# Residual additions of the output projection and of the feed-forward down projection moved from the vector engine to accumulating DMAs

A Trainium2 kernel in Tile, reviewed for correctness before it was run.

## The reference

~~~python
import math
import jax, jax.numpy as jnp
from jax import lax
import numpy as np
D_MODEL = 2048
BATCH = 1
SEQ = 512
DEPTH = 1
HEAD_DIM = 64
A_Q_HEADS = 16
A_KV_HEADS = 4
A_GROUP = A_Q_HEADS // A_KV_HEADS
WINDOW = 128
B_HEADS = 16
BLOCK = 128
D_FF = ((8 * D_MODEL // 3 + 255) // 256) * 256
EPS = 1e-6
A_Q_W = A_Q_HEADS * HEAD_DIM
A_KV_W = A_KV_HEADS * HEAD_DIM
B_W = B_HEADS * HEAD_DIM
IN_SPLITS = (A_Q_W, A_KV_W, A_KV_W, B_W, B_W, B_W, D_MODEL, D_MODEL)
IN_WIDTH = sum(IN_SPLITS)
IN_OFFSETS = tuple(int(o) for o in np.cumsum(IN_SPLITS)[:-1])
kernel_name = "hybrid_swa_sink_stickbreaking_gated"
def rmsnorm(x, g):
    xf = x.astype(jnp.float32)
    inv = lax.rsqrt(jnp.mean(xf * xf, axis=-1, keepdims=True) + EPS)
    return (xf * inv * g.astype(jnp.float32)).astype(x.dtype)
def alibi_slopes(n_heads):
    h = jnp.arange(1, n_heads + 1, dtype=jnp.float32)
    return jnp.exp2(-8.0 * h / n_heads)
def sliding_window_attention(q, k, v, sinks):
    B, S = q.shape[0], q.shape[1]
    nb = S // BLOCK
    qb = q.reshape(B, nb, BLOCK, A_KV_HEADS, A_GROUP, HEAD_DIM)
    kb = k.reshape(B, nb, BLOCK, A_KV_HEADS, HEAD_DIM)
    vb = v.reshape(B, nb, BLOCK, A_KV_HEADS, HEAD_DIM)
    pad_k = jnp.zeros_like(kb[:, :1])
    pad_v = jnp.zeros_like(vb[:, :1])
    kk = jnp.concatenate([jnp.concatenate([pad_k, kb[:, :-1]], axis=1), kb], axis=2)
    vv = jnp.concatenate([jnp.concatenate([pad_v, vb[:, :-1]], axis=1), vb], axis=2)
    scale = 1.0 / math.sqrt(HEAD_DIM)
    s = jnp.einsum('bnqhgd,bnkhd->bnhgqk', qb, kk).astype(jnp.float32) * scale
    qi = jnp.arange(BLOCK)[:, None]
    ki = jnp.arange(2 * BLOCK)[None, :]
    dist = (BLOCK + qi - ki)
    blk = jnp.arange(nb)[:, None, None]
    valid = (dist >= 0) & (dist < WINDOW)
    valid = valid[None] & ((blk > 0) | (ki[None] >= BLOCK))
    slopes = alibi_slopes(A_Q_HEADS).reshape(A_KV_HEADS, A_GROUP)
    s = s - slopes[:, :, None, None] * dist.astype(jnp.float32)[None, None]
    s = jnp.where(valid[None, :, None, None], s, -jnp.inf)
    sink = sinks.astype(jnp.float32).reshape(A_KV_HEADS, A_GROUP)[None, None, :, :, None, None]
    sink = jnp.broadcast_to(sink, s.shape[:-1] + (1,))
    p = jax.nn.softmax(jnp.concatenate([s, sink], axis=-1), axis=-1)[..., :-1]
    o = jnp.einsum('bnhgqk,bnkhd->bnqhgd', p.astype(v.dtype), vv)
    return o.reshape(B, S, A_Q_W)
def stick_breaking_attention(q, k, v):
    B, S = q.shape[0], q.shape[1]
    nb = S // BLOCK
    scale = 1.0 / math.sqrt(HEAD_DIM)
    qb = q.reshape(B, nb, BLOCK, B_HEADS, HEAD_DIM).transpose(1, 0, 2, 3, 4)
    kpos = jnp.arange(S)
    def one_block(args):
        qblk, i = args
        z = jnp.einsum('bqhd,bkhd->bhqk', qblk, k).astype(jnp.float32) * scale
        tpos = i * BLOCK + jnp.arange(BLOCK)
        causal = kpos[None, :] < tpos[:, None]
        log_beta = jax.nn.log_sigmoid(z)
        log_fail = jnp.where(causal, jax.nn.log_sigmoid(-z), 0.0)
        suffix = lax.cumsum(log_fail, axis=3, reverse=True) - log_fail
        a = jnp.where(causal, jnp.exp(log_beta + suffix), 0.0)
        return jnp.einsum('bhqk,bkhd->bqhd', a.astype(v.dtype), v)
    o = lax.map(one_block, (qb, jnp.arange(nb)))
    return o.transpose(1, 0, 2, 3, 4).reshape(B, S, B_W)
def swiglu(h, w_in, w_down):
    gu = h @ w_in
    gate, up = jnp.split(gu, 2, axis=-1)
    return (jax.nn.silu(gate) * up) @ w_down
def setup_inputs(seed: int = 0) -> dict:
    key = jax.random.key(seed)
    ks = jax.random.split(key, 12)
    f32 = jnp.float32
    def w(k, shape, fan_in):
        return jax.random.normal(k, shape, f32) * (fan_in ** -0.5)
    def gain(k, shape):
        return 1.0 + 0.02 * jax.random.normal(k, shape, f32)
    return {
        "x": jax.random.normal(ks[0], (BATCH, SEQ, D_MODEL), f32),
        "norm_mix_g": gain(ks[1], (DEPTH, D_MODEL)),
        "w_in": w(ks[2], (DEPTH, D_MODEL, IN_WIDTH), D_MODEL),
        "sink_logits": 0.5 * jax.random.normal(ks[3], (DEPTH, A_Q_HEADS), f32),
        "w_branch_a": w(ks[4], (DEPTH, A_Q_W, D_MODEL), A_Q_W),
        "w_branch_b": w(ks[5], (DEPTH, B_W, D_MODEL), B_W),
        "w_out": w(ks[6], (DEPTH, D_MODEL, D_MODEL), D_MODEL),
        "norm_ffn_g": gain(ks[7], (DEPTH, D_MODEL)),
        "w_ffn_in": w(ks[8], (DEPTH, D_MODEL, 2 * D_FF), D_MODEL),
        "w_ffn_down": w(ks[9], (DEPTH, D_FF, D_MODEL), D_FF),
        "norm_final_g": gain(ks[10], (D_MODEL,)),
    }
def reference(x, norm_mix_g, w_in, sink_logits, w_branch_a, w_branch_b, w_out,
              norm_ffn_g, w_ffn_in, w_ffn_down, norm_final_g):
    B, S, _ = x.shape
    for layer in range(DEPTH):
        h = rmsnorm(x, norm_mix_g[layer])
        proj = h @ w_in[layer]
        qa, ka, va, qb, kb, vb, ga, gb = jnp.split(proj, IN_OFFSETS, axis=-1)
        ya = sliding_window_attention(
            qa.reshape(B, S, A_Q_HEADS, HEAD_DIM),
            ka.reshape(B, S, A_KV_HEADS, HEAD_DIM),
            va.reshape(B, S, A_KV_HEADS, HEAD_DIM),
            sink_logits[layer]) @ w_branch_a[layer]
        yb = stick_breaking_attention(
            qb.reshape(B, S, B_HEADS, HEAD_DIM),
            kb.reshape(B, S, B_HEADS, HEAD_DIM),
            vb.reshape(B, S, B_HEADS, HEAD_DIM)) @ w_branch_b[layer]
        merged = jax.nn.sigmoid(ga) * ya + jax.nn.sigmoid(gb) * yb
        x = x + merged @ w_out[layer]
        x = x + swiglu(rmsnorm(x, norm_ffn_g[layer]), w_ffn_in[layer], w_ffn_down[layer])
    return rmsnorm(x, norm_final_g)
_drawn_inputs = setup_inputs
def setup_inputs(seed=0):
    import zlib
    import numpy as np
    out = dict(_drawn_inputs(seed))
    spreads = {}
    factors = {'norm_mix_g': 5.139, 'sink_logits': 16.011, 'norm_ffn_g': 4.046, 'norm_final_g': 8.205}
    for name, (base, spread) in spreads.items():
        noise = np.random.default_rng([zlib.crc32(name.encode()), seed]).standard_normal(out[name].shape)
        drawn = base * np.exp(spread * noise) if base else spread * noise
        out[name] = __import__('jax').numpy.asarray(drawn.astype(out[name].dtype))
    for name, factor in factors.items():
        out[name] = (out[name] * factor).astype(out[name].dtype)
    return out
~~~

## The kernel before

This version passed the check below.

~~~python
from collections import deque
from contextlib import ExitStack
import concourse.bass as bass
import concourse.tile as tile
from concourse import mybir
from concourse.masks import make_identity
from concourse._compat import with_exitstack
F32 = mybir.dt.float32
F32R = mybir.dt.float32r
I32 = mybir.dt.int32
AF = mybir.ActivationFunctionType
ALU = mybir.AluOpType
AX = mybir.AxisListType
P = 128
T = 512
NT = T // P
D = 2048
KD = D // P
HD = 64
NHA = 16
NKV = 4
NHB = 16
DFF = 5632
KF = DFF // P
EPS = 1e-6
SCALE = 0.125
FAR = 3.0e38
GC = 256
O_QA = 0
O_KA = 1024
O_VA = 1280
O_QB = 1536
O_KB = 2560
O_VB = 3584
O_GA = 4608
O_GB = 6656
FF_PARTS = (8, 8, 8, 10, 10)
@with_exitstack
def kernel_body(
    ctx: ExitStack,
    tc: tile.TileContext,
    x: bass.AP,
    norm_mix_g: bass.AP,
    w_in: bass.AP,
    sink_logits: bass.AP,
    w_branch_a: bass.AP,
    w_branch_b: bass.AP,
    w_out: bass.AP,
    norm_ffn_g: bass.AP,
    w_ffn_in: bass.AP,
    w_ffn_down: bass.AP,
    norm_final_g: bass.AP,
    out: bass.AP,
):
    nc = tc.nc
    x, out = x[0], out[0]
    w_in, w_ba, w_bb, w_o = w_in[0], w_branch_a[0], w_branch_b[0], w_out[0]
    w_fi, w_fd = w_ffn_in[0], w_ffn_down[0]
    cp = ctx.enter_context(tc.tile_pool(name="cp", bufs=1))
    wp = ctx.enter_context(tc.tile_pool(name="wp", bufs=3))
    tp = ctx.enter_context(tc.tile_pool(name="tp", bufs=79))
    ps = ctx.enter_context(tc.tile_pool(name="ps", bufs=4, space=bass.MemoryType.PSUM))
    dp = ctx.enter_context(tc.tile_pool(name="dp", bufs=1, space=bass.MemoryType.DRAM))
    serial = [0]
    def uid(s):
        serial[0] += 1
        return f"{s}_{serial[0]}"
    def slot(s, dt=F32, w=T):
        return tp.tile([P, w], dt, tag="t", name=uid(s))
    def small(s, w, dt=F32, bufs=2):
        return cp.tile([P, w], dt, tag=s, name=uid(s), bufs=bufs)
    def const(s, w, dt=F32):
        return cp.tile([P, w], dt, tag=s, name=s)
    def bank(tag):
        return ps.tile([P, T], F32, tag=tag, name=uid(tag))
    def f(ap):
        return ap.bitcast(F32)
    mm = nc.tensor.matmul
    def transpose(o, i):
        mm(o, lhsT=i, rhs=ident, is_transpose=True, start=True, stop=True)
    ident = const("ident", P)
    make_identity(nc, ident)
    ones = const("ones", P)
    nc.vector.memset(ones, 1.0)
    def load_after(s, src, after):
        t = slot(s)
        nc.vector.tensor_copy(t[:, :1], after[:, :1])
        nc.sync.dma_start(out=t, in_=src)
        return t
    class Weights:
        AHEAD = 2
        def __init__(self):
            self.todo = deque()
            self.ready = deque()
        def add(self, w, k0, nk, c0, ncol):
            self.todo.append((w, k0, nk, c0, ncol))
        def split(self):
            w, k0, nk, c0, ncol = self.todo.popleft()
            raw = wp.tile([P, 1024], F32, tag="raw", name=uid("raw"))
            hi = wp.tile([P, 1024], F32R, tag="whi", name=uid("whi"))
            lo = wp.tile([P, 1024], F32R, tag="wlo", name=uid("wlo"))
            n = nk * ncol
            nc.sync.dma_start(
                out=raw[:, :n].rearrange("p (k c) -> p k c", k=nk),
                in_=w[k0 * P : (k0 + nk) * P, c0 : c0 + ncol].rearrange("(k p) c -> p k c", p=P),
            )
            nc.scalar.copy(hi[:, :n], raw[:, :n])
            nc.vector.tensor_tensor(out=lo[:, :n], in0=raw[:, :n], in1=f(hi[:, :n]), op=ALU.subtract)
            self.ready.append(
                (
                    hi[:, :n].rearrange("p (k c) -> p k c", k=nk),
                    lo[:, :n].rearrange("p (k c) -> p k c", k=nk),
                    nk,
                )
            )
        def next(self):
            while self.todo and len(self.ready) <= self.AHEAD:
                self.split()
            return self.ready.popleft()
    W = Weights()
    def plan_cols(w, nk, c0):
        for k in range(0, nk, 4):
            W.add(w, k, 4, c0, GC)
    def plan_rows(w, k0, nk, n):
        for k in range(0, nk, 2):
            W.add(w, k0 + k, 2, n * T, T)
    gates_at = {("a", 0): 1, ("a", 1): 1, ("a", 2): 1, ("a", 3): 1, ("b", 0): 2, ("b", 1): 2, ("b", 2): 3, ("b", 3): 5}
    order_in, ng = [O_KA, O_VA], 0
    for mixer, g in gates_at:
        order_in += [o + GC * g for o in ((O_QA,) if mixer == "a" else (O_VB, O_QB, O_KB))]
        for _ in range(gates_at[mixer, g]):
            order_in.append(O_GA + GC * ng)
            ng += 1
    assert ng == 16 and O_GB == O_GA + 8 * GC
    for k, n in ((0, 2), (2, 2), (4, 4), (8, 4), (12, 4)):
        W.add(w_in, k, n, order_in[0], GC)
    for c0 in order_in[1:]:
        plan_cols(w_in, KD, c0)
    for g in range(8):
        plan_cols(w_ba, 8, g * GC)
        plan_cols(w_bb, 8, g * GC)
    for n in range(4):
        plan_rows(w_o, 0, KD, n)
    f0 = 0
    for p, nf in enumerate(FF_PARTS):
        for g in range(nf // 2):
            plan_cols(w_fi, KD, (f0 + 2 * g) * P)
            plan_cols(w_fi, KD, DFF + (f0 + 2 * g) * P)
        for n in range(4 if p < len(FF_PARTS) - 1 else 3):
            plan_rows(w_fd, f0, nf, n)
        f0 += nf
    pieces = deque()
    step = [0]
    pace = [1.0, 0.0]
    def gap():
        step[0] += 1
        pace[1] = min(pace[1] + pace[0], 2.0)
        if pieces and pieces[0][0] <= step[0] and pace[1] >= 1.0:
            pace[1] -= 1.0
            pieces.popleft()[1]()
    def later(fn, delay=3):
        pieces.append((step[0] + delay, fn))
    def features(nk, hi, lo, banks):
        k = 0
        while k < nk:
            wh, wl, n = W.next()
            for kk in range(n):
                for m, b in enumerate(banks):
                    c = slice(m * P, (m + 1) * P)
                    mm(b, lhsT=wh[:, kk, c], rhs=hi[k], start=(k == 0), stop=False)
                    mm(b, lhsT=wh[:, kk, c], rhs=lo[k], start=False, stop=False)
                    mm(b, lhsT=wl[:, kk, c], rhs=hi[k], start=False, stop=(k == nk - 1))
                k += 1
                gap()
    def tokens(nk, hi, lo, banks):
        k = 0
        while k < nk:
            wh, wl, n = W.next()
            for kk in range(n):
                for t in range(NT):
                    o = banks[t // 2][:, (t % 2) * GC : (t % 2 + 1) * GC]
                    c = slice(t * P, (t + 1) * P)
                    first, last = k == 0 and t % 2 == 0, k == nk - 1 and t % 2 == 1
                    mm(o, lhsT=hi[k][:, c], rhs=wh[:, kk, :], start=first, stop=False)
                    mm(o, lhsT=hi[k][:, c], rhs=wl[:, kk, :], start=False, stop=False)
                    mm(o, lhsT=lo[k][:, c], rhs=wh[:, kk, :], start=False, stop=last)
                k += 1
                gap()
    def rsqrt_mean(o, ssum, w, tmp):
        v, r, q = tmp
        nc.vector.tensor_scalar(out=v, in0=ssum, scalar1=1.0 / D, scalar2=EPS, op0=ALU.mult, op1=ALU.add)
        nc.scalar.activation(out=r, in_=v, func=AF.Sqrt)
        nc.vector.reciprocal(q, r)
        nc.vector.tensor_tensor(out=r, in0=q, in1=v, op=ALU.mult)
        nc.vector.scalar_tensor_tensor(out=r, in0=r, scalar=-0.5, in1=q, op0=ALU.mult, op1=ALU.mult)
        nc.vector.scalar_tensor_tensor(out=o, in0=r, scalar=1.5, in1=q, op0=ALU.add, op1=ALU.mult)
    def along_rows(col):
        b = bank("at")
        for t in range(NT):
            diag = slot("diag", w=P)
            nc.vector.tensor_scalar(out=diag, in0=ident, scalar1=col[:, t : t + 1], scalar2=None, op0=ALU.mult)
            mm(b[:, t * P : (t + 1) * P], lhsT=ones, rhs=diag, start=True, stop=True)
        return b
    upper = []
    def split_features(b, g):
        hi, lo = slot("fh", F32R), slot("fl", F32R)
        upper.append(nc.scalar.activation(out=hi, in_=b, func=AF.Copy, scale=g))
        nc.vector.scalar_tensor_tensor(out=lo, in0=b, scalar=g, in1=f(hi), op0=ALU.mult, op1=ALU.subtract)
        return hi, lo
    gcol = const("gcol", 2 * KD)
    grow = slot("grow", w=P)
    nc.scalar.dma_start(out=grow[:KD], in_=norm_mix_g[0].rearrange("(k p) -> k p", p=P))
    nc.scalar.dma_start(out=grow[KD : 2 * KD], in_=norm_ffn_g[0].rearrange("(k p) -> k p", p=P))
    sink = const("sink", NHA)
    nc.scalar.dma_start(out=sink, in_=sink_logits[0].partition_broadcast(P))
    XP = [(0, 256), (256, 256), (512, 512), (1024, 512), (1536, 512)]
    xs = {}
    def load_x(c):
        c0, n = XP[c]
        m = T // n
        for t in range(0, NT, m):
            s = slot("x").rearrange("p (t c) -> p t c", t=m)
            nc.sync.dma_start(
                out=s, in_=x[t * P : (t + m) * P, c0 : c0 + n].rearrange("(t p) c -> p t c", p=P)
            )
            for j in range(m):
                xs[c, t + j] = s[:, j]
    load_x(0)
    W.split()
    load_x(1)
    gb = bank("at")
    mm(gb[:, : 2 * KD], lhsT=grow[: 2 * KD], rhs=ident[: 2 * KD, : 2 * KD], is_transpose=True, start=True, stop=True)
    nc.vector.tensor_copy(gcol, gb[:, : 2 * KD])
    hh, hl = [None] * KD, [None] * KD
    ss = const("ss", NT * len(XP))
    def load_h(k):
        c = max(i for i, (c0, n) in enumerate(XP) if c0 <= k * P)
        j = k - XP[c][0] // P
        b = bank("at")
        for t in range(NT):
            transpose(b[:, t * P : (t + 1) * P], xs[c, t][:, j * P : (j + 1) * P])
        hh[k], hl[k] = split_features(b, gcol[:, k : k + 1])
    def squares(c):
        for t in range(NT):
            j = len(XP) * t + c
            nc.scalar.activation(out=xs[c, t], in_=xs[c, t], func=AF.Square, accum_out=ss[:, j : j + 1])
    kb = [bank("mm") for _ in range(2)]
    load_h(0)
    W.split()
    load_x(2)
    load_h(1)
    for c in range(len(XP)):
        if c + 3 < len(XP):
            load_x(c + 3)
        wh, wl, nk = W.next()
        for kk in range(nk):
            k = XP[c][0] // P + kk
            if k + 2 < KD:
                load_h(k + 2)
            for m in range(2):
                cc = slice(m * P, (m + 1) * P)
                mm(kb[m], lhsT=wh[:, kk, cc], rhs=hh[k], start=(k == 0), stop=False)
                mm(kb[m], lhsT=wh[:, kk, cc], rhs=hl[k], start=False, stop=False)
                mm(kb[m], lhsT=wl[:, kk, cc], rhs=hh[k], start=False, stop=(k == KD - 1))
    for c in range(len(XP)):
        with tc.issue_after(upper[min(KD - 1, XP[c][0] // P + 6)].ins):
            squares(c)
    dist = []
    for b, base in enumerate((0, P)):
        df = const(f"dist{b}", 2 * P)
        di = df.bitcast(I32)
        nc.gpsimd.iota(di, pattern=[[-1, 2 * P]], base=base, channel_multiplier=1)
        nc.vector.tensor_copy(df, di)
        nc.gpsimd.affine_select(
            out=df, in_=df, pattern=[[-1, 2 * P]], compare_op=ALU.is_ge, fill=FAR, base=base, channel_multiplier=1
        )
        nc.gpsimd.affine_select(
            out=df, in_=df, pattern=[[1, 2 * P]], compare_op=ALU.is_gt, fill=FAR, base=P - base, channel_multiplier=-1
        )
        dist.append(df)
    ssum = const("ssum", NT)
    nc.vector.tensor_reduce(out=ssum, in_=ss.rearrange("p (t c) -> p t c", t=NT), axis=AX.X, op=ALU.add)
    inv_tok = const("inv_tok", NT)
    rsqrt_mean(inv_tok, ssum, NT, [small(s, NT) for s in ("rv", "rr", "rq")])
    ib = along_rows(inv_tok)
    inv_bc, invq_bc = const("inv_bc", T), const("invq_bc", T)
    nc.scalar.copy(inv_bc, ib)
    nc.scalar.activation(out=invq_bc, in_=ib, func=AF.Copy, scale=SCALE)
    LOW, HIGH = slice(0, HD), slice(HD, P)
    def scaled(b, by):
        v = slot("v")
        nc.vector.tensor_tensor(out=v, in0=b, in1=by, op=ALU.mult)
        return v
    def split_q(b):
        v = scaled(b, invq_bc)
        res = []
        for me, other in ((LOW, HIGH), (HIGH, LOW)):
            s = slot("q", F32R)
            nc.scalar.copy(s[me], v[me])
            nc.vector.tensor_tensor(out=s[other], in0=v[me], in1=f(s[me]), op=ALU.subtract)
            res.append(s)
        return res
    def split_k(b):
        v = scaled(b, inv_bc)
        res, low = [], slot("kl", F32R)
        for me, other in ((LOW, HIGH), (HIGH, LOW)):
            s = slot("kh", F32R)
            nc.scalar.copy(s[me], v[me])
            nc.vector.tensor_copy(s[other], v[me])
            nc.vector.tensor_tensor(out=low[me], in0=v[me], in1=f(s[me]), op=ALU.subtract)
            res.append(s)
        return res, low
    def split_v(banks):
        res = []
        for t in range(NT):
            b = banks[t // 2][:, (t % 2) * GC : (t % 2 + 1) * GC]
            b3 = b.rearrange("p (h e) -> p h e", e=HD)
            s = slot("vv", F32R)
            s3 = s.rearrange("p (h e) -> p h e", e=P)
            inv = inv_tok[:, t : t + 1]
            nc.scalar.activation(out=s3[:, :, :HD], in_=b3, func=AF.Copy, scale=inv)
            nc.vector.scalar_tensor_tensor(
                out=s3[:, :, HD:], in0=b3, scalar=inv, in1=f(s3[:, :, :HD]), op0=ALU.mult, op1=ALU.subtract
            )
            res.append(s)
        return res
    def halves_to(o, b, tmp, cols):
        nc.vector.tensor_tensor(out=o, in0=b[LOW, cols], in1=tmp[LOW, cols], op=ALU.add)
    gate_d = [dp.tile([P, T], F32, tag=f"gate{m}", name=f"gate{m}") for m in range(2 * KD)]
    gate_no = [0]
    def gates(n):
        for _ in range(n):
            g = gate_no[0]
            gate_no[0] += 1
            if g == 15:
                split_mixed(gate_tile[0])
            gbk = [bank("mm") for _ in range(2)]
            features(KD, hh, hl, gbk)
            for m in range(2):
                v = scaled(gbk[m], inv_bc)
                nc.scalar.dma_start(out=gate_d[2 * g + m], in_=v)
            gate_tile[0] = v
    gate_tile = [None]
    yh, yl = [None] * 16, [None] * 16
    def split_mixed(v):
        assert not pieces
        rows = [load_after("yr", y_d[k], v) for k in range(5)]
        for k in range(16):
            if k + 5 < 16:
                rows.append(load_after("yr", y_d[k + 5], v))
            yh[k], yl[k] = slot("yh", F32R), slot("yl", F32R)
            nc.scalar.copy(yh[k], rows[k])
            nc.vector.tensor_tensor(out=yl[k], in0=rows[k], in1=f(yh[k]), op=ALU.subtract)
    y_d = [dp.tile([P, T], F32, tag=f"y{k}", name=f"y{k}") for k in range(16)]
    kah, kal = [], []
    for m in range(2):
        v = scaled(kb[m], inv_bc)
        for me, other in ((LOW, HIGH), (HIGH, LOW)):
            a, b = slot("kah", F32R), slot("kal", F32R)
            nc.scalar.copy(a[me], v[me])
            nc.scalar.copy(a[other], v[me])
            nc.vector.tensor_tensor(out=b[me], in0=v[me], in1=f(a[me]), op=ALU.subtract)
            nc.vector.tensor_tensor(out=b[other], in0=v[me], in1=f(a[me]), op=ALU.subtract)
            kah.append(a)
            kal.append(b)
    vbanks = [bank("mm") for _ in range(2)]
    tokens(KD, hh, hl, vbanks)
    va = split_v(vbanks)
    Q = P // 4
    def unblock(z, n, share):
        t = slot("turned")
        z4 = z[:, : n * P].rearrange("p (n c q) -> p n c q", n=n, c=4)
        t4 = t[:, : n * P].rearrange("p (n r q) -> p n r q", n=n, r=4)
        for i in range(16):
            r, c = i // 4, i % 4
            copy = nc.scalar.copy if (i + 1) * share // 16 > i * share // 16 else nc.vector.tensor_copy
            copy(t4[c * Q : (c + 1) * Q, :, r], z4[r * Q : (r + 1) * Q, :, c])
        return t
    def split_turned(z, n, hi, lo, share):
        t = unblock(z, n, share)[:, : n * P]
        nc.scalar.copy(hi, t)
        nc.vector.tensor_tensor(out=lo, in0=t, in1=f(hi), op=ALU.subtract)
    def unit_a(g, i, q, y):
        st = {}
        k0 = max(0, i - 1) * P
        tiles = [i] if i == 0 else [i - 1, i]
        def scores():
            s = [slot("s"), slot("s")]
            mx, nm, rs, es = [small(n, 4, bufs=3) for n in ("mx", "nm", "rs", "es")]
            for j in range(2):
                b = bank("at")
                for h in range(2):
                    o = b[:, h * 2 * P : (h + 1) * 2 * P]
                    qs = q[2 * j + h][:, i * P : (i + 1) * P]
                    mm(o, lhsT=qs, rhs=kah[g][:, k0 : k0 + 2 * P], start=True, stop=False)
                    mm(o, lhsT=qs, rhs=kal[g][:, k0 : k0 + 2 * P], start=False, stop=True)
                for h in range(2):
                    o = slice(h * 2 * P, (h + 1) * 2 * P)
                    slope = 2.0 ** (-8.0 * (4 * g + 2 * j + h + 1) / NHA)
                    nc.vector.scalar_tensor_tensor(
                        out=s[j][:, o], in0=dist[min(i, 1)], scalar=-slope, in1=b[:, o], op0=ALU.mult, op1=ALU.add
                    )
                nc.vector.tensor_reduce(
                    out=mx[:, 2 * j : 2 * j + 2], in_=s[j].rearrange("p (h k) -> p h k", h=2), axis=AX.X, op=ALU.max
                )
            sk = sink[:, 4 * g : 4 * g + 4]
            nc.vector.tensor_tensor(out=mx, in0=mx, in1=sk, op=ALU.max)
            nc.vector.tensor_scalar(out=nm, in0=mx, scalar1=-1.0, scalar2=None, op0=ALU.mult)
            nc.vector.tensor_tensor(out=es, in0=sk, in1=mx, op=ALU.subtract)
            nc.scalar.activation(out=es, in_=es, func=AF.Exp)
            for h in range(4):
                o = s[h // 2][:, (h % 2) * 2 * P : (h % 2 + 1) * 2 * P]
                nc.scalar.activation(
                    out=o, in_=o, func=AF.Exp, bias=nm[:, h : h + 1], accum_out=rs[:, h : h + 1]
                )
            nc.vector.tensor_tensor(out=rs, in0=rs, in1=es, op=ALU.add)
            nc.vector.reciprocal(es, rs)
            for h in range(4):
                o = s[h // 2][:, (h % 2) * 2 * P : (h % 2 + 1) * 2 * P]
                nc.vector.tensor_scalar(out=o, in0=o, scalar1=es[:, h : h + 1], scalar2=None, op0=ALU.mult)
            st["s"] = s
        def turn(j):
            z = slot("z")
            for m in range(2):
                a = st["s"][m].rearrange("p (h k) -> p h k", h=2)[:, :, j * P : (j + 1) * P]
                nc.vector.transpose(z[:, m * 2 * P : (m + 1) * 2 * P].rearrange("p (h k) -> p h k", h=2), a)
            ph, pl = slot("ph", F32R), slot("pl", F32R)
            split_turned(z, NT, ph, pl, 10)
            st["p", j] = (ph, pl)
        def values():
            b = bank("at")
            n = len(tiles)
            for j, t in enumerate(tiles):
                vv = va[t][:, g * P : (g + 1) * P]
                ph, pl = st["p", j]
                mm(b, lhsT=vv, rhs=ph, start=(j == 0), stop=False)
                mm(b, lhsT=vv, rhs=pl, start=False, stop=(j == n - 1))
            tmp = slot("tmp")
            nc.scalar.copy(tmp[LOW], b[HIGH])
            for h in range(4):
                halves_to(y[h // 2][(LOW, HIGH)[h % 2], i * P : (i + 1) * P], b, tmp, slice(h * P, (h + 1) * P))
            if i == NT - 1:
                for j in range(2):
                    nc.scalar.dma_start(out=y_d[2 * g + j], in_=y[j])
        return scores, [lambda j=j: turn(j) for j in range(len(tiles))], values
    history = []
    def push_a(unit):
        history.append(unit)
        n = len(history) - 1
        if unit is not None:
            later(unit[0])
        if n >= 2 and history[n - 2] is not None:
            for fn in history[n - 2][1]:
                later(fn)
        if n >= 3 and history[n - 3] is not None:
            later(history[n - 3][2])
    for g in range(4):
        qb = [bank("mm") for _ in range(2)]
        features(KD, hh, hl, qb)
        q = split_q(qb[0]) + split_q(qb[1])
        y = [None, None]
        def lazy(g=g, q=q, y=y):
            for i in range(NT):
                u = unit_a(g, i, q, y)
                if i == 0:
                    first = u[2]
                    def start(first=first, y=y):
                        y[0], y[1] = slot("ya"), slot("ya")
                        first()
                    u = (u[0], u[1], start)
                push_a(u)
        lazy()
        pace[0] = 0.36
        gates(gates_at["a", g])
    for _ in range(3):
        push_a(None)
    def strictly_before(ap, fill):
        nc.gpsimd.affine_select(
            out=ap, in_=ap, pattern=[[-1, P]], compare_op=ALU.is_gt, fill=fill, base=0, channel_multiplier=1
        )
    zero = slot("zero", w=P)
    nc.gpsimd.memset(zero, 0.0)
    corner = [[const(f"corner{e}{j}", 2 * P, F32R) for j in range(2)] for e in range(2)]
    for pair in corner:
        for c in pair:
            nc.vector.tensor_copy(c[:, :P], zero)
    def head_b(h, q, kh, kl, part, v, y):
        st = {}
        def scores(i):
            n = (i + 1) * P
            w = max(n, 2 * P)
            b = bank("at")
            qs = q[:, i * P : (i + 1) * P]
            mm(b[:, :w], lhsT=qs, rhs=kh[:, :w], start=True, stop=False)
            mm(b[:, :w], lhsT=qs[part], rhs=kl[part, :w], start=False, stop=True)
            if i == 3:
                a = slot("a")[:, :n]
            elif i == 2:
                st["a02"] = slot("a")
                a = st["a02"][:, P:]
            elif i == 1:
                a = slot("a")[:, :n]
            else:
                a = st["a02"][:, :P]
            fl = slot("fl")[:, :n]
            nc.scalar.activation(out=fl, in_=b[:, :n], func=AF.Sigmoid, scale=-1.0)
            strictly_before(fl[:, n - P :], 1.0)
            nc.scalar.activation(out=a, in_=b[:, :n], func=AF.Sigmoid)
            strictly_before(a[:, n - P :], 0.0)
            nc.vector.tensor_tensor_scan(fl[:, ::-1], fl[:, ::-1], fl[:, ::-1], 1.0, ALU.mult, ALU.bypass)
            nc.vector.tensor_tensor(out=a[:, : n - 1], in0=a[:, : n - 1], in1=fl[:, 1:n], op=ALU.mult)
            st["a", i] = a
        def turn(j):
            w = (NT - j) * P
            z = slot("z")
            for i in range(j, NT):
                nc.vector.transpose(z[:, (i - j) * P : (i - j + 1) * P], st["a", i][:, j * P : (j + 1) * P])
            if j == NT - 1:
                th, tl = corner[h % 2]
                oh, ol = th[:, P:], tl[:, P:]
            else:
                th, tl = slot("ath", F32R)[:, :w], slot("atl", F32R)[:, :w]
                oh, ol = th, tl
            split_turned(z, NT - j, oh, ol, 8)
            st["t", j] = (th, tl)
        def values():
            b = bank("at")
            c = h % 4
            vv = [v[j][:, c * P : (c + 1) * P] for j in range(NT)]
            mm(b, lhsT=vv[0], rhs=st["t", 0][0], start=True, stop=False)
            for j in (1, 2, 3):
                for t in st["t", j]:
                    mm(b[:, min(j, 2) * P :], lhsT=vv[j], rhs=t, start=False, stop=False)
            mm(b, lhsT=vv[0], rhs=st["t", 0][1], start=False, stop=True)
            tmp = slot("tmp")
            nc.scalar.copy(tmp[LOW], b[HIGH])
            if h % 2 == 0:
                y[0] = slot("yb")
            halves_to(y[0][(LOW, HIGH)[h % 2]], b, tmp, slice(0, T))
            if h % 2 == 1:
                nc.scalar.dma_start(out=y_d[8 + h // 2], in_=y[0])
        return scores, turn, values
    heads = []
    pace_b = 0.45
    def push_b(head):
        heads.append(head)
        n = len(heads) - 1
        for i in (3, 2, 1, 0):
            if head is not None:
                later(lambda i=i: head[0](i))
            if n >= 1 and heads[n - 1] is not None:
                later(lambda j=3 - i, hd=heads[n - 1]: hd[1](j))
        if n >= 2 and heads[n - 2] is not None:
            later(heads[n - 2][2])
    for g in range(4):
        vbanks = [bank("mm") for _ in range(2)]
        tokens(KD, hh, hl, vbanks)
        v = split_v(vbanks)
        qb = [bank("mm") for _ in range(2)]
        features(KD, hh, hl, qb)
        q = split_q(qb[0]) + split_q(qb[1])
        kbk = [bank("mm") for _ in range(2)]
        features(KD, hh, hl, kbk)
        pace[0] = pace_b
        for pr in range(2):
            kh, kl = split_k(kbk[pr])
            y = [None]
            for e in range(2):
                push_b(head_b(4 * g + 2 * pr + e, q[2 * pr + e], kh[e], kl, (LOW, HIGH)[e], v, y))
        if g == 3:
            push_b(None)
            push_b(None)
            pace[0] = len(pieces) / (16.0 * (gates_at["b", g] - 1) - 6)
        gates(gates_at["b", g])
    v = gate_tile[0]
    mh, ml = [None] * KD, [None] * KD
    for g in range(8):
        sg = []
        for m in range(4):
            sg.append(load_after("sg", gate_d[(m // 2) * KD + 2 * g + m % 2], v))
        for s in sg:
            nc.scalar.activation(out=s, in_=s, func=AF.Sigmoid)
        ab = [bank("mm") for _ in range(2)]
        features(8, yh[:8], yl[:8], ab)
        for m in range(2):
            nc.vector.tensor_tensor(out=sg[m], in0=ab[m], in1=sg[m], op=ALU.mult)
        bb = [bank("mm") for _ in range(2)]
        features(8, yh[8:], yl[8:], bb)
        for m in range(2):
            k = 2 * g + m
            nc.vector.tensor_tensor(out=sg[2 + m], in0=bb[m], in1=sg[2 + m], op=ALU.mult)
            nc.vector.tensor_tensor(out=sg[m], in0=sg[m], in1=sg[2 + m], op=ALU.add)
            mh[k], ml[k] = slot("mh", F32R), slot("ml", F32R)
            nc.scalar.copy(mh[k], sg[m])
            nc.vector.tensor_tensor(out=ml[k], in0=sg[m], in1=f(mh[k]), op=ALU.subtract)
        v = sg[1]
    fh, fl = [None] * KD, [None] * KD
    x2 = [[None] * 4 for _ in range(NT)]
    ss2 = const("ss2", 4 * NT)
    def rows(nk, hi, lo, banks):
        k = 0
        while k < nk:
            wh, wl, n = W.next()
            for kk in range(n):
                for t in range(NT):
                    c = slice(t * P, (t + 1) * P)
                    mm(banks[t], lhsT=hi[k][:, c], rhs=wh[:, kk, :], start=(k == 0), stop=False)
                    mm(banks[t], lhsT=hi[k][:, c], rhs=wl[:, kk, :], start=False, stop=False)
                    mm(banks[t], lhsT=lo[k][:, c], rhs=wh[:, kk, :], start=False, stop=(k == nk - 1))
                k += 1
                gap()
    def square_of(x, to):
        o = slot("j", w=x.shape[-1])
        nc.scalar.activation(out=o, in_=x, func=AF.Square, accum_out=to)
    def turn_x1(k, tag):
        if k < KD - 4:
            z = slot("z")
            for t in range(NT):
                nc.vector.transpose(
                    z[:, t * P : (t + 1) * P], x2[t][k // 4][:, (k % 4) * P : (k % 4 + 1) * P]
                )
            fh[k], fl[k] = split_features(unblock(z, NT, 8), gcol[:, KD + k : KD + k + 1])
            return
        b = bank(tag)
        for t in range(NT):
            transpose(b[:, t * P : (t + 1) * P], x2[t][k // 4][:, (k % 4) * P : (k % 4 + 1) * P])
        fh[k], fl[k] = split_features(b, gcol[:, KD + k : KD + k + 1])
    for n in range(4):
        tag = ("mm", "at")[n % 2]
        for t in range(NT):
            x2[t][n] = load_after("x2", x[t * P : (t + 1) * P, n * T : (n + 1) * T], v)
        ob = [bank(tag) for _ in range(NT)]
        rows(KD, mh, ml, ob)
        for t in range(NT):
            nc.vector.tensor_tensor(out=x2[t][n], in0=x2[t][n], in1=ob[t], op=ALU.add)
            square_of(x2[t][n], ss2[:, 4 * t + n : 4 * t + n + 1])
        v = x2[0][n]
        for k in range(4 * n, 4 * n + 4):
            later(lambda k=k, tag=tag: turn_x1(k, tag), 4 if n < 3 else 2)
    def norm2():
        inv2 = const("inv2", NT)
        nc.vector.tensor_reduce(out=inv2, in_=ss2.rearrange("p (t c) -> p t c", t=NT), axis=AX.X, op=ALU.add)
        rsqrt_mean(inv2, inv2, NT, [small(s, NT) for s in ("rv", "rr", "rq")])
        nc.scalar.copy(inv2_bc, along_rows(inv2))
    inv2_bc = cp.tile([P, T], F32, tag="inv_bc", name="inv2_bc")
    later(norm2, 2)
    sst = const("sst", 4 * NT + 1)
    tail_w = []
    gf = [None] * 4
    def split_tail(k):
        raw = wp.tile([P, 1024], F32, tag="raw", name=uid("raw"))
        nc.sync.dma_start(
            out=raw.rearrange("p (k c) -> p k c", k=2),
            in_=w_fd[k * P : (k + 2) * P, 3 * T :].rearrange("(k p) c -> p k c", p=P),
        )
        for j in range(2):
            r = raw[:, j * T : (j + 1) * T]
            a, b = slot("dh", F32R), slot("dl", F32R)
            nc.scalar.copy(a, r)
            nc.vector.tensor_tensor(out=b, in0=r, in1=f(a), op=ALU.subtract)
            tail_w.append((a, b))
    def tail_next():
        if len(tail_w) < FF_PARTS[-1]:
            split_tail(KF - FF_PARTS[-1] + len(tail_w))
    def finish(t):
        tot, inv = small("tot", 1), small("inv3", 1)
        nc.vector.tensor_reduce(
            out=tot, in_=sst[:, 4 * t : 4 * t + (5 if t == NT - 1 else 4)], axis=AX.X, op=ALU.add
        )
        rsqrt_mean(inv, tot, 1, [small(s, 1) for s in ("ra", "rb", "rc")])
        for m in range(4):
            if m % 2:
                nc.scalar.activation(out=x2[t][m], in_=x2[t][m], func=AF.Copy, scale=inv)
            else:
                nc.vector.tensor_scalar(out=x2[t][m], in0=x2[t][m], scalar1=inv, scalar2=None, op0=ALU.mult)
            nc.sync.dma_start(out=out[t * P : (t + 1) * P, m * T : (m + 1) * T], in_=x2[t][m])
    f0 = 0
    for p, nf in enumerate(FF_PARTS):
        last_part = p == len(FF_PARTS) - 1
        ah, al = [], []
        for g in range(nf // 2):
            gbk = [bank("mm") for _ in range(2)]
            features(KD, fh, fl, gbk)
            if p == 0 and g == 0:
                while pieces:
                    pieces.popleft()[1]()
            sl = []
            for m in range(2):
                v = scaled(gbk[m], inv2_bc)
                nc.scalar.activation(out=v, in_=v, func=AF.Silu)
                sl.append(v)
            ub = [bank("mm") for _ in range(2)]
            features(KD, fh, fl, ub)
            for m in range(2):
                u = scaled(ub[m], inv2_bc)
                nc.vector.tensor_tensor(out=u, in0=u, in1=sl[m], op=ALU.mult)
                a, b = slot("ah", F32R), slot("al", F32R)
                nc.scalar.copy(a, u)
                nc.vector.tensor_tensor(out=b, in0=u, in1=f(a), op=ALU.subtract)
                ah.append(a)
                al.append(b)
        if last_part:
            for n in range(4):
                gf[n] = load_after("gf", norm_final_g[n * T : (n + 1) * T].partition_broadcast(P), f(al[-1]))
        for n in range(4):
            tag = ("at", "mm")[n % 2]
            banks = [bank(tag) for _ in range(NT)]
            if last_part and n == 3:
                break
            if last_part and n >= 1:
                for k in range(nf // 2):
                    later(tail_next, 2)
            rows(nf, ah, al, banks)
            for t in range(NT):
                nc.vector.tensor_tensor(out=x2[t][n], in0=x2[t][n], in1=banks[t], op=ALU.add)
                if last_part:
                    square_of(x2[t][n], sst[:, 4 * t + n : 4 * t + n + 1])
                    nc.vector.tensor_tensor(out=x2[t][n], in0=x2[t][n], in1=gf[n], op=ALU.mult)
        if last_part:
            extra = bank("at")
            for t in range(NT):
                c = slice(t * P, (t + 1) * P)
                if t < NT - 1:
                    parts = [(banks[t], slice(0, T))]
                else:
                    parts = [(banks[t][:, : T // 2], slice(0, T // 2)), (extra[:, : T // 2], slice(T // 2, T))]
                for e, (b, cols) in enumerate(parts):
                    for k in range(nf):
                        wa, wb = tail_w[k]
                        mm(b, lhsT=ah[k][:, c], rhs=wa[:, cols], start=(k == 0), stop=False)
                        mm(b, lhsT=ah[k][:, c], rhs=wb[:, cols], start=False, stop=False)
                        mm(b, lhsT=al[k][:, c], rhs=wa[:, cols], start=False, stop=(k == nf - 1))
                    xt = x2[t][3][:, cols]
                    nc.vector.tensor_tensor(out=xt, in0=xt, in1=b, op=ALU.add)
                    square_of(xt, sst[:, 4 * t + 3 + e : 4 * t + 4 + e])
                    nc.vector.tensor_tensor(out=xt, in0=xt, in1=gf[3][:, cols], op=ALU.mult)
                finish(t)
        f0 += nf
_INS = [
    "x",
    "norm_mix_g",
    "w_in",
    "sink_logits",
    "w_branch_a",
    "w_branch_b",
    "w_out",
    "norm_ffn_g",
    "w_ffn_in",
    "w_ffn_down",
    "norm_final_g",
]
_OUTS = [((1, T, D), "float32")]
def kernel(**inputs):
    import numpy as _np
    import concourse.bacc as _bacc
    from concourse.bass_utils import run_bass_kernel_spmd as _run
    nc = _bacc.Bacc("TRN2", target_bir_lowering=False, num_devices=1)
    arrays, args = {}, []
    for name in _INS:
        a = _np.ascontiguousarray(inputs[name])
        arrays[f"in_{name}_dram"] = a
        args.append(nc.dram_tensor(f"in_{name}_dram", a.shape, mybir.dt.from_np(a.dtype), kind="ExternalInput").ap())
    for i, (shape, dtype) in enumerate(_OUTS):
        dt = mybir.dt.from_np(_np.dtype(dtype))
        args.append(nc.dram_tensor(f"out_{i}_dram", shape, dt, kind="ExternalOutput").ap())
    with tile.TileContext(nc, schedule_with_timeline_sim=True) as tc:
        kernel_body(tc, *args)
    r = _run(nc, [arrays], core_ids=[0])
    return r.results[0]["out_0_dram"]
~~~

## The change

The change takes most residual additions off the vector engine. For the first three column blocks of the output projection, the scalar engine copies the PSUM result into the residual tile, and a DMA on the gpsimd queue adds the input `x` from DRAM in flight. For every feed-forward part but the last, the scalar engine copies the down-projection result to a staging tile, and a gpsimd DMA adds it into the resident residual. The fourth column block and the last part keep the vector add, so the critical ends of both phases do not wait for a DMA.

~~~diff
--- before.py
+++ after.py
@@ -627,13 +627,20 @@
         fh[k], fl[k] = split_features(b, gcol[:, KD + k : KD + k + 1])
     for n in range(4):
         tag = ("mm", "at")[n % 2]
         for t in range(NT):
-            x2[t][n] = load_after("x2", x[t * P : (t + 1) * P, n * T : (n + 1) * T], v)
+            if n == 3:
+                x2[t][n] = load_after("x2", x[t * P : (t + 1) * P, n * T : (n + 1) * T], v)
+            else:
+                x2[t][n] = slot("x2")
         ob = [bank(tag) for _ in range(NT)]
         rows(KD, mh, ml, ob)
         for t in range(NT):
-            nc.vector.tensor_tensor(out=x2[t][n], in0=x2[t][n], in1=ob[t], op=ALU.add)
+            if n == 3:
+                nc.vector.tensor_tensor(out=x2[t][n], in0=x2[t][n], in1=ob[t], op=ALU.add)
+            else:
+                nc.scalar.copy(x2[t][n], ob[t])
+                nc.gpsimd.dma_start(out=x2[t][n], in_=x[t * P : (t + 1) * P, n * T : (n + 1) * T], accum_op=ALU.add)
             square_of(x2[t][n], ss2[:, 4 * t + n : 4 * t + n + 1])
         v = x2[0][n]
         for k in range(4 * n, 4 * n + 4):
             later(lambda k=k, tag=tag: turn_x1(k, tag), 4 if n < 3 else 2)
@@ -711,8 +718,13 @@
                 for k in range(nf // 2):
                     later(tail_next, 2)
             rows(nf, ah, al, banks)
             for t in range(NT):
+                if not last_part:
+                    s = slot("st")
+                    nc.scalar.copy(s, banks[t])
+                    nc.gpsimd.dma_start(out=x2[t][n], in_=s, accum_op=ALU.add)
+                    continue
                 nc.vector.tensor_tensor(out=x2[t][n], in0=x2[t][n], in1=banks[t], op=ALU.add)
                 if last_part:
                     square_of(x2[t][n], sst[:, 4 * t + n : 4 * t + n + 1])
                     nc.vector.tensor_tensor(out=x2[t][n], in0=x2[t][n], in1=gf[n], op=ALU.mult)
~~~

## The check

The check is the build for the chip, then a run in the instruction-level simulator with its race detector on. The run must end, and the outputs must be finite and agree with the reference within bounds. The ways it can end:

A. it passes
B. a data race: two accesses to the same memory (SBUF, PSUM or DRAM) that nothing orders, a PSUM bank conflict among them
C. a semaphore race: a wait that different increments can meet, or an increment or clear that is not ordered with a wait and can change what the wait sees
D. deadlock or hang: instructions wait on each other for ever, whether the build finds the cycle, the simulator stops, or the run times out
E. NaN or inf turns up in an output or on the way
F. wrong values: finite, but they differ from the reference by more than the check allows
G. a read of memory that was never written or still holds another tile's data, or an access out of bounds
H. the build refuses the kernel: no space, an operand or instruction that the hardware rules do not allow, or a check of the builder such as low-precision accumulation
I. the chip stops the program with an error

## The review, before the run

**Order on `x2`, output projection.** For `n < 3` the first write is now `nc.scalar.copy(x2[t][n], ob[t])`, which covers the whole `[128, 512]` tile. The accumulating DMA names the same tile as `out`. The copy and the DMA are therefore a tracked write-after-write, and the issuing queue waits for the scalar engine. `square_of` and the transposes in `turn_x1` read `x2` after the DMA in program order, so they wait for its completion. The DMA's hidden read of its destination is covered by the same edge.

**Order on `x2`, feed-forward.** The DMA with `in_=s` waits for the copy into `s`. It also waits for earlier readers of `x2[t][n]`: the squares, the vector transposes and the PE transposes for `k >= 12`. All `turn_x1` pieces are traced before this point, because `while pieces` in part 0, group 0 leaves none queued. Parts 0 to 3 each accumulate once into the same tile.

The Trainium skill's page "DMA: Bandwidth & Descriptors" warns that an accumulate beside another access of the same bytes loses writes unless the earlier semaphore is awaited. Each accumulate writes the whole tile, so consecutive ones are a tracked write-after-write. This is the place that deserves the least trust: if the tracker treated two DMAs of one queue as ordered, it would add no wait of its own between parts p and p+1. Nothing in the code suggests that it does. The vector add in the last part reads `x2` behind the fourth DMA in the same way.

**Slots of tag "t" (79).**
- Output projection, worst point in `n = 3`: 32 for `mh`/`ml`, 16 for `x2`, 24 for `fh`/`fl`, plus `z`, `turned` and one `j`. That is about 75. The first nine-tenths of the phase holds fewer slots than before, because `x2` is no longer prefetched for `n < 3`.
- Feed-forward part 3: 32 for `fh`/`fl`, 16 for `x2`, 20 for `ah`/`al`, which is 68. Eleven remain for `st`, and each `st` is freed by its own DMA, which needs no later tile.

**Deadlock.** First writes keep code order: `x2[0]`, `j`, `x2[1]`, `j` and so on. The copy of `ob[1]` therefore cannot pass the square of `x2[0]`, which waits for a DMA. Four DMA latencies line up per column block. This costs time and holds banks longer, but nothing upstream depends on them. Rows of the next block use the other PSUM tag. `load_after` at `n == 3` waits for `x2[0][2]`, which is earlier work only.

**PSUM.** Each bank's reader changes from vector to scalar engine. The bank is still released after a tracked read, and tags and counts are unchanged.

**Uninitialised reads.** No reader touches `x2[t][n]` or `st` before its full write. All 16 columns of `ss2` are still written by `square_of`.

**Build rules.** The same page allows per-element accumulation only from GpSimd, and both new DMAs use `nc.gpsimd.dma_start`. It also discusses accumulation into SBUF as well as HBM. All operands are float32, so there is no cast. Shapes agree at 128 by 512, with contiguous 2 KiB rows. Pools and `bufs` are unchanged, so SBUF space is as before (158 KiB for `tp`, 36 KiB for `wp`, about 12 KiB for `cp`), and the descriptor scratch is reserved outside the usable 208 KiB. The earlier version had no gpsimd DMA, so the `accum_op` path is new to this kernel.

**Numerics.** The result is the same fp32 sum of the PSUM value and the residual, only added elsewhere. No part is added twice, because `continue` skips the old vector add, and `x` is loaded by `load_after` only for `n == 3`.

Chances: A 80, B 6, C 2, D 4, E 1, F 2, G 1, H 4, I 0.

Forecast: A

## The result

The version passed the check. It also gave the right result on a Trainium2 chip.

## Which parts matter

Each of these was run through the same check:

- the change without its part at lines 631 to 631 (from `x2[t][n] = load_after("x2", x[t * P : (t + 1) * P, n * T : (n + 1) * T`) of the kernel before: passed the check
- the change without its part at lines 635 to 635 (from `nc.vector.tensor_tensor(out=x2[t][n], in0=x2[t][n], in1=ob[t], op=ALU.`) of the kernel before: read memory that it had not written, or went out of bounds ("RuntimeError: Attempt to read data for sbuf tensor x2_1663_10770 (id: 1438) accessed memory that's potentially conflicting with /   - sg_1570_10162 (line 69, id: 1360)")
- the change without its part at lines 715 to 715 (from `nc.vector.tensor_tensor(out=x2[t][n], in0=x2[t][n], in1=banks[t], op=A`) of the kernel before: passed the check

## Why

The version passes because each accumulating DMA finds its destination fully written earlier in code order: by the copy just before it in the output projection, and by the resident residual in the feed-forward parts, where the copy fills the DMA's source. Every reader of the sum comes after that DMA in code order. No semaphore is written by hand in the kernel, so the waits come from tracked reads and writes of tiles. The check's race detector was on and reported nothing.

**Output projection, `n < 3`.** `x2[t][n] = slot("x2")` writes nothing. The first write is `nc.scalar.copy(x2[t][n], ob[t])`, which covers all 128 by 512 elements. The DMA with `in_=x[...]` and `accum_op=ALU.add` then adds the input. `square_of` and the transposes in `turn_x1` read the tile afterwards.

The runs with parts left out decide how the two halves of this edit hang together.

- With the load kept for every `n`, the version still passed. The copy overwrites the loaded `x`, so `x` enters the sum once, through the DMA. The new branch at the load is therefore not needed for correctness; it only drops a redundant load.
- With the old vector add kept for every `n`, while the load was dropped for `n < 3`, the check stopped on the read. The add takes `in0=x2[t][n]`, and nothing had written that tile. Its bytes still belonged to an earlier `sg` tile, as the message says: "accessed memory that's potentially conflicting with". So the copy is what makes the unloaded slot legal to read.

Putting the DMA before the copy would break the same rule from the other side. The accumulate would read an unwritten slot, and the copy would then erase `x` (not run).

**Feed-forward, parts 0 to 3.** `nc.scalar.copy(s, banks[t])` fills a fresh `st` tile, and `nc.gpsimd.dma_start(out=x2[t][n], in_=s, accum_op=ALU.add)` adds it to the residual. Each `x2` tile is accumulated into four times here, once per part. Each accumulate reads and writes the whole tile, so part p+1 has to follow part p. The vector add of the last part has to follow the fourth.

Without a wait between two of them an addition could be lost, as the Trainium skill's page "DMA: Bandwidth & Descriptors" says of any accumulate beside another access to the same bytes (not run). With this part left out the version also passed, so the other two parts do not need the feed-forward edit.

`continue` keeps the old vector add from running on the same bank. Without it each of these four contributions would be added twice, giving finite wrong values (not run).

**Slots.** In part 3 the tag "t" holds 32 tiles for `fh`/`fl`, 16 for `x2` and 20 for `ah`/`al`, which is 68 of 79. Each `st` is freed by its own DMA, which waits only on earlier work. The build and the run ended, so no cycle over slots exists.

**Numerics.** All operands of the moved additions are fp32, and the residual receives the same terms as before.

The evidence does not show which waits were emitted, how near the slot count comes to a limit, or whether the change saves time.

## On a chip

The version gave the right result on a Trainium2 chip, but the number of runs is not shown. A lost accumulate depends on timing, so one right result does not by itself prove the ordering; that rests on the tracked accesses and on the race detector's silence. The SBUF page adds that a vector operation in a 2-port mode can hold up gpsimd descriptor generation, which would cost time and leave the values alone; no timing is shown.

## The review in hindsight

The forecast was right. The deciding step was to pair each accumulating DMA with the full write before it and the readers after it: "For `n < 3` the first write is now `nc.scalar.copy(x2[t][n], ob[t])`, which covers the whole `[128, 512]` tile." The run that kept the old vector add confirms that this copy carries the weight, since the unloaded slot is refused as soon as something else reads it first.

The review also picked the proper place to distrust, successive accumulates into one resident tile, and argued that they are a tracked write-after-write. It left that step at "Nothing in the code suggests that it does", which is an absence of evidence; the pass with the race detector on supports it.

One real flaw is the phrase "The first nine-tenths of the phase holds fewer slots than before". No count supports that fraction. The dropped prefetch covers `n < 3`, three of the four column blocks. The forecast did not rest on it.

## What to carry to other kernels

When a preload is dropped because a later operation will supply the value, check that the bytes of the tile are written before the first remaining operation that reads them; the run with the old add kept shows that a read before that write is refused. When an addition becomes an accumulating DMA, treat its destination as both read and written. Then check that the DMA waits for the previous writer and for earlier readers of the old value, that every reader of the sum waits for the DMA, and that no old add still runs on the same data. Issue it from the gpsimd queue, the only one the skill's DMA page allows for accumulation.
